# A change to a kernel

A Trainium2 kernel in Tile. Each change is traced through the code before it is run; then its result is given, and at the end why.

## The inputs

From the reference program:

~~~python
D_MODEL = 1024
BATCH = 1
SEQ = 1024
DEPTH = 1
MIX_WIDTH = D_MODEL
HEAD_DIM = 64
ATTN_WIDTH = MIX_WIDTH // 2
N_Q_HEADS = ATTN_WIDTH // HEAD_DIM
N_KV_HEADS = 2
KV_WIDTH = N_KV_HEADS * HEAD_DIM
TOK_WIDTH = MIX_WIDTH - ATTN_WIDTH
N_TOK_HEADS = TOK_WIDTH // HEAD_DIM
N_IN = ATTN_WIDTH + 2 * KV_WIDTH + 2 * TOK_WIDTH
CHUNK = 128
Q_BLOCK = 128
GRID_W = 64
ROPE_THETA = 10000.0
D_FF = 2816
CONV_W = 3
N_MOD = 6
EPS = 1e-6
SSM_D_INNER = D_MODEL
SSM_HEAD_DIM = 64
SSM_HEADS = SSM_D_INNER // SSM_HEAD_DIM
SSM_GROUPS = 4
SSM_STATE = 128
SSM_CONV = 4
SSM_CHUNK = 128
SSM_CONV_DIM = SSM_D_INNER + 2 * SSM_GROUPS * SSM_STATE
ATT_D = D_MODEL
ATT_HEAD_DIM = 64
ATT_HEADS = ATT_D // ATT_HEAD_DIM
ATT_BLOCK = 128
RMS_EPS = 1e-6
IN_SPLITS = (SSM_D_INNER, SSM_CONV_DIM, SSM_HEADS, ATT_D, ATT_D, ATT_D, ATT_HEADS, ATT_D, D_MODEL, D_MODEL)
IN_COLS = SSM_D_INNER + SSM_CONV_DIM + SSM_HEADS + 4 * ATT_D + ATT_HEADS + 2 * D_MODEL
_drawn_inputs = setup_inputs
def setup_inputs(seed=0):
    out = dict(first_inputs(seed))
    for name, value in second_inputs(seed + 1).items():
        if name != "x":
            out[name + "_2"] = value
    return out
def setup_inputs(seed=0):
    import zlib
    import numpy as np
    out = dict(_drawn_inputs(seed))
    spreads = {}
    factors = {'b_ada': 2.739,
     'g_norm1': 3.273,
     'g_q': 8.0,
     'g_k': 8.0,
     'g_tok_v': 6.277,
     'b_s': 8.0,
     'g_attn_out': 3.711,
     'g_tok_out': 4.104,
     'g_norm2': 3.174,
     'b_conv': 8.0,
     'conv_b_2': 2.815}
    for name, (base, spread) in spreads.items():
        noise = np.random.default_rng([zlib.crc32(name.encode()), seed]).standard_normal(out[name].shape)
        drawn = base * np.exp(spread * noise) if base else spread * noise
        out[name] = __import__('jax').numpy.asarray(drawn.astype(out[name].dtype))
    for name, factor in factors.items():
        out[name] = (out[name] * factor).astype(out[name].dtype)
    return out
~~~

## The kernel

This version passes the check below. Parts that the changes do not touch are left out, as marked.

~~~python
from contextlib import ExitStack, contextmanager
import concourse.bass as bass
import concourse.tile as tile
from concourse import mybir
F32 = mybir.dt.float32
F32R = mybir.dt.float32r
BF16 = mybir.dt.bfloat16
AF = mybir.ActivationFunctionType
ALU = mybir.AluOpType
AX = mybir.AxisListType
P = 128
BIG = 1.0e30
NF = 22
class Ctx:
# ... lines 15 to 22 left out
    def name(self, s):
        self.n += 1
        return f"{s}_{self.n}"
# ... lines 26 to 29 left out
    def pool(self, name, side="left", **tags):
        with self.tc.tile_pool(name=name, bufs=1, side=side, reuse_waits="tile") as p:
            old = dict(self.sb)
            self.sb.update({t: (p, n) for t, n in tags.items()})
            yield
            self.sb = {t: v for t, v in self.sb.items() if t not in tags}
            self.sb.update({t: v for t, v in old.items() if t in tags})
# ... lines 37 to 43 left out
    def t(self, tag, s, shape, dt=F32):
        p, n = self.sb[tag]
        return p.tile(list(shape), dt, name=self.name(s), tag=tag, bufs=n)
    def pg(self, s, shape=(P, 1024), dt=F32):
        return self.t("pg", s, shape, dt)
    def hp(self, s, shape=(P, 512), dt=F32):
        return self.t("hp", s, shape, dt)
    def ge(self, s, shape=(P, 512), dt=F32):
        return self.t("ge", s, shape, dt)
    def st(self, s, shape=(P, 16)):
        return self.const.tile(list(shape), F32, name=self.name(s), tag="st", bufs=24)
    def ps(self, tag, s, dt=F32, w=512):
        p, n = self.pp[tag]
        return p.tile([P, w], dt, name=self.name(s), tag=tag, bufs=n)
    def split(self, hi, lo, src, eng=None):
        i = self.nc.scalar.copy(hi, src)
        eng = eng or self.nc.vector
        eng.tensor_tensor(out=lo, in0=src, in1=hi.bitcast(F32), op=ALU.subtract)
        return i
    def after(self, ins, other):
        if other is not None:
            self.tc.add_manual_dep(ins.ins, other.ins.name, mybir.DependencyInfo(
                mybir.DependencyClass.NoSync, mybir.DependencyReason.DATA), reason="order")
    def rstd(self, ss, n, width, r=None, eps=1e-6):
        t = self.st("ms")
        r = self.st("rstd") if r is None else r
        self.nc.vector.tensor_scalar(out=t[:, :width], in0=ss, scalar1=1.0 / n, scalar2=eps,
                                     op0=ALU.mult, op1=ALU.add)
        self.nc.gpsimd.tensor_tensor(out=r[:, :width], in0=t[:, :width],
                                     in1=self.mhalf[:, :width], op=ALU.pow)
        return r[:, :width]
    def plan(self, specs):
        self.specs, self.at, self.ready = specs, 0, 0
        self.done = {}
        self.land, self.parts = {}, {}
        self.w_dma(0)
# ... lines 80 to 107 stand in the diff
            return his[k // per][:, k % per, :], los[k // per][:, k % per, :]
        self.parts[n] = part
        self.ready += 1
        if load:
            self.w_dma(n + 1)
    def weights(self, ahead=True):
        n = self.at
        self.at += 1
        while self.ready <= n + ahead and self.ready < len(self.specs):
            self.w_next()
        return self.parts.pop(n)
    def mm3(self, out, lhs, rhs, first, last, **kw):
# ... lines 120 to 123 left out
        self.last = mm(out, ll, rh, start=False, stop=last, **kw)
        return i
    def act(self, s, tag="act"):
        tiles = {}
# ... lines 128 to 133 left out
    def gemm_tok(self, out, act, w, i):
        s = slice(i % 4 * P, i % 4 * P + P)
# ... lines 136 to 138 left out
        self.done[self.chunk] = self.last
    def gemm_ch(self, out, act, w, b):
        for k in range(8):
            i = self.mm3(out, w(k), act(k, b), k == 0, k == 7)
            if k == 0 and self.lag and len(self.trail) >= self.lag:
                self.after(i, self.trail[-self.lag])
            if k % 2 and k < 7:
                yield 1.3
        self.done[self.chunk] = self.last
    def transpose_half(self, srcs, dst, scale, bias=None, tag="T", how="dve"):
        t = self.ps(tag, "tr")
        for j in range(4):
            self.nc.tensor.transpose(t[:, j * P:(j + 1) * P], srcs[j], self.ident)
        self.scale_split(t, dst, scale, bias, how)
    def scale_split(self, t, dst, scale, bias=None, how="dve"):
        nc = self.nc
        h, l = dst
        if how == "dve" and bias is None:
# ... lines 157 to 160 left out
        f = self.ge("trf")
        if how == "dve":
            nc.vector.tensor_scalar(out=f, in0=t, scalar1=scale, scalar2=bias,
                                    op0=ALU.mult, op1=ALU.add)
        elif bias is None:
# ... lines 166 to 169 left out
        eng = nc.gpsimd if how == "pool" else nc.vector
        eng.tensor_tensor(out=l, in0=f, in1=h.bitcast(F32), op=ALU.subtract)
    def sumsq(self, src, acc):
        junk = self.hp("junk", (P, 1024), BF16)
        n = src.shape[-1]
        self.nc.scalar.activation(junk[:, :n], src, AF.Square, accum_out=acc)
    def norm_tile(self, x, out):
        ss = self.st("ssn")
# ... lines 178 to 180 left out
    def to_act(self, xn, dst, b, scale, bias=None, tag="T"):
        for k in range(8):
            self.transpose_half([x[:, k * P:(k + 1) * P] for x in xn], dst(k, b),
                                scale[:, k:k + 1], None if bias is None else bias[:, k:k + 1],
                                tag, "act" if k % 2 and bias is not None else "dve")
            yield 0.44
    def bcast_row(self, dst, row):
        self.nc.sync.dma_start(dst, row.unsqueeze(0).to_broadcast([P, row.shape[0]]))
def interleave(main, *others):
    gens = [[g, t, 0.0] for g, t in others]
    done = 0.0
    for dt in main[0]:
        done += dt
        for g in gens:
            while g[0] is not None and g[2] / g[1] < done / main[1]:
                try:
                    g[2] += next(g[0])
                except StopIteration:
                    g[0] = None
    for g in gens:
        if g[0] is not None:
            drain(g[0])
def drain(gen):
    for _ in gen:
        pass
def chain(*gens):
    for g in gens:
        yield from g
def half(gen):
    done = 0.0
    while done < 5:
        dt = next(gen)
        done += dt
# ... lines 214 to 217 left out
def load_columns(cx, I):
    nc = cx.nc
    groups = [
        [("c", I["c"][0])],
        [("g_norm1", I["g_norm1"][0]), ("g_norm2", I["g_norm2"][0]),
         ("g_attn_out", I["g_attn_out"][0]), ("g_tok_out", I["g_tok_out"][0]),
         ("b_ada", I["b_ada"][0]), ("pre_norm_g_2", I["pre_norm_g_2"][0]),
         ("ssm_norm_g_2", I["ssm_norm_g_2"][0]),
         ("b_s", I["b_s"][0].rearrange("h p -> (h p)")), ("conv_b_2", I["conv_b_2"][0])],
        [("w_conv0", I["w_conv"][0, 0]), ("w_conv1", I["w_conv"][0, 1])],
        [("w_conv2", I["w_conv"][0, 2]), ("b_conv", I["b_conv"][0])],
        [("conv_w_2", I["conv_w_2"][0].rearrange("t c -> (t c)"))],
    ]
    cx.col = {}
    for gi, grp in enumerate(groups):
        rows = cx.ge("rows", (P, P))
        r = 0
        spans = []
        for nm, ap in grp:
            n = ap.shape[0] // P
            nc.scalar.dma_start(rows[r:r + n, :], ap.rearrange("(r p) -> r p", p=P))
            spans.append((nm, r, n))
            r += n
        t = cx.ps("T", "colT")
        nc.tensor.transpose(t[:, :r], rows[:r, :], cx.ident[:r, :r])
        cols = cx.keep([P, r], f"cols{gi}")
        nc.vector.tensor_copy(cols, t[:, :r])
        for nm, r0, n in spans:
            cx.col[nm] = cols[:, r0:r0 + n]
        yield
def first_layer(cx, I, specs, x4_scr):
    nc = cx.nc
    tt = nc.vector.tensor_tensor
    ts = nc.vector.tensor_scalar
    stt = nc.vector.scalar_tensor_tensor
    x = I["x"][0]
    w_ada = I["w_ada"][0]
    gt_scr = nc.dram_tensor("scr_gt", (2, 1024), F32, kind="Internal").ap()
    psum = ExitStack()
    psum.enter_context(cx.psum("ps1", S=2, T=3, V=1))
    setup(cx, I)
    columns = load_columns(cx, I)
    next(columns)
    sc = cx.keep([P, 8], "silu_c")
    nc.scalar.activation(sc, cx.col["c"], AF.Silu)
    next(columns)
    b_ada = cx.col["b_ada"]
    def ada(runs, eng):
        n = len(runs)
        acc.append(cx.hp("acc", (P, n, 512)))
        for k in range(8):
            wt = cx.ge("wada", (P, n, 512))
            for j, c in enumerate(runs):
# ... lines 271 to 273 left out
            else:
                eng.scalar_tensor_tensor(out=acc[-1], in0=wt, scalar=sc[:, k:k + 1],
                                         in1=acc[-1], op0=ALU.mult, op1=ALU.add)
            yield 0.6 * n
    acc = []
    def ada_cols(a, c0, out, gain=None):
        t = cx.ps("T", "modc")
# ... lines 281 to 283 left out
        tt(out=out, in0=t[:, 0:4], in1=b_ada[:, c0 // P:c0 // P + 4], op=ALU.add)
        if gain is not None:
            stt(out=out, in0=out, scalar=1.0, in1=gain, op0=ALU.add, op1=ALU.mult)
    def ada_row(a, c0, dst):
        row = cx.ge("gtrow")
        nc.sync.dma_start(row[:1], I["b_ada"][0:1, c0:c0 + 512])
        t = cx.ps("T", "modr")
        nc.tensor.matmul(t, cx.ones, a, start=True, stop=True)
        tt(out=row[:1], in0=t[:1], in1=row[:1], op=ALU.add)
# ... lines 293 to 335 left out
        pin(tt(out=sh1[:, r], in0=t[:, 0:2], in1=b_ada[:, r], op=ALU.add))
        tt(out=a1[:, r], in0=t[:, 2:4], in1=b_ada[:, 8 + 2 * q:10 + 2 * q], op=ALU.add)
# ... lines 338 to 346 left out
    wa, tiles = {}, {}
# ... lines 348 to 354 left out
    kv_first = cx.ps("S", "tok", w=1024)
    def x_next(k):
        tiles[k] = cx.ps("S", "tr", w=1024)[:, :512] if k % 4 == 3 else cx.ps("T", "tr")
# ... lines 358 to 385 left out
        for nm, mul in (("k", 1.0), ("q", 0.125)):
# ... lines 387 to 398 left out
    def later(n, fn, *args):
        pend.append([n, fn, args])
# ... lines 401 to 410 left out
        o = cx.ps("S", "tok", w=1024) if begun is None else begun
# ... lines 412 to 419 left out
    q_st, kk, vst = {}, {}, {}
    zu, at = {}, {}
    w_sT = {}
    def head_rms_rope(raw, nh, tab, b):
# ... lines 424 to 431 left out
        for blk in range(4):
            o = blk ^ 1
            tt(out=sq[:, :, :, blk * 16:blk * 16 + 16], in0=raw[:, :, :, o * 16:o * 16 + 16],
               in1=tb[:, :, 64 + blk * 16:80 + blk * 16].unsqueeze(2)
               .to_broadcast([P, 4, nh, 16]), op=ALU.mult)
        tt(out=raw, in0=raw, in1=tb[:, :, :64].unsqueeze(2).to_broadcast(shape), op=ALU.mult)
        tt(out=raw, in0=raw, in1=sq, op=ALU.add)
        rv = raw.rearrange("p a h d -> p (a h) d")
        tt(out=rv, in0=rv, in1=r.unsqueeze(2).to_broadcast([P, 4 * nh, 64]), op=ALU.mult)
    def transposes_r(dst, srcs):
        t = cx.ps("T", "trr", F32R)
        for j, s in enumerate(srcs):
            nc.tensor.transpose(t[:, j * P:(j + 1) * P], s, cx.identr)
        nc.scalar.copy(dst, t.bitcast(F32))
    def kv_half(w, b):
        if b == 0:
            for c in range(2):
                kk[c] = cx.pg("kk", dt=F32R)
                vst[c] = cx.pg("vst", (P, 4, 2, 128), F32R)
# ... lines 451 to 453 left out
        raw = cx.hp("kraw", (P, 4, 2, 64))
        nc.scalar.copy(raw.rearrange("p j h d -> p j (h d)"), o[:, :, :128])
        v = o[:, :, 128:].rearrange("p j (h d) -> p j h d", h=2)
        vd = vst[b].rearrange("p j h (s d) -> p j h s d", s=2)
        nc.scalar.copy(vd[:, :, :, 0], v)
        tt(out=vd[:, :, :, 1], in0=v, in1=vd[:, :, :, 0].bitcast(F32), op=ALU.subtract)
# ... lines 460 to 463 left out
        klo = cx.hp("klo", (P, 4, 2, 64), F32R)
        nc.scalar.copy(kh[:, :, :, 0, :], raw)
        nc.scalar.copy(kh[:, :, :, 1, :], raw)
        tt(out=klo, in0=raw, in1=kh[:, :, :, 0, :].bitcast(F32), op=ALU.subtract)
        s = slice(b * 512, b * 512 + 512)
        for c in range(2):
            later(3, transposes_r, kk[c][:, s],
                  [kh[:, j, c].rearrange("p a d -> p (a d)") for j in range(4)])
        later(3, transposes_r, kk["lo"][:, s],
              [klo[:, j].rearrange("p a d -> p (a d)") for j in range(4)])
    def q_half(c, w, b):
# ... lines 475 to 483 left out
        for e in range(2):
# ... lines 485 to 489 left out
            for h in range(0, 4, 2):
                later(3 + e, q_trans, c, b, e, h, qs)
    def q_trans(c, b, e, h, qs):
        t = cx.ps("T", "trr", F32R)
# ... lines 494 to 501 left out
    def load_ws(cc):
        ws = cx.ge("ws", (P, 4, P))
        nc.sync.dma_start(ws, I["w_s"][0, 4 * cc:4 * cc + 4].rearrange("h p q -> p h q"))
        w_sT[cc] = (cx.hp("wsh", dt=F32R), cx.hp("wsl", dt=F32R))
        def split():
            t = cx.ps("T", "wsT")
            for h in range(4):
                nc.tensor.transpose(t[:, h * P:(h + 1) * P], ws[:, h], cx.ident)
            cx.split(*w_sT[cc], t)
        later(2, split)
    def v_half(cc, w, b):
        o = yield from tok_half(w, hT, b)
        vp = cx.pg("v", (P, 2, 2, 256))
        vv = [vp[:, 0], vp[:, 1]]
        for e in range(2):
            nc.scalar.activation(vv[e].rearrange("p a d -> p (a d)"),
# ... lines 518 to 521 left out
        for v in vv:
            vr = v.rearrange("p a (h d) -> p (a h) d", d=64)
            sq = cx.ge("vsq", (P, 8, 64))
            nc.scalar.activation(sq, vr, AF.Square)
            s = cx.st("vss")
            nc.vector.tensor_reduce(out=s[:, :8], in_=sq, axis=AX.X, op=ALU.add)
            r = cx.rstd(s[:, :8], 64.0, 8)
            tt(out=vr, in0=vr, in1=r.unsqueeze(2).to_broadcast([P, 8, 64]), op=ALU.mult)
            tt(out=vr, in0=vr, in1=gv_row.unsqueeze(1).to_broadcast([P, 8, 64]), op=ALU.mult)
            vh = cx.hp("vh", (P, 2, 256), F32R)
            nc.scalar.copy(vh, v)
            vl = cx.hp("vl", (P, 2, 256), F32R)
            tt(out=vl, in0=v, in1=vh.bitcast(F32), op=ALU.subtract)
            vs.append((vh, vl))
# ... lines 536 to 540 left out
    def mix(cc, b, vs, h):
        wh, wl = (w[:, h * P:(h + 1) * P] for w in w_sT[cc])
        s = slice(h * 64, h * 64 + 64)
        o = cx.ps("V", "mix")[:, :256]
        for e, (vh, vl) in enumerate(vs):
            cx.mm3(o[:, e * 128:e * 128 + 128], (wh, wl), (vh[:, :, s], vl[:, :, s]), True,
                   True)
        u = zu[cc, b][:, :, s]
        stt(out=u, in0=o.rearrange("p (a d) -> p a d", d=64),
            scalar=cx.col["b_s"][:, 4 * cc + h:4 * cc + h + 1], in1=u,
            op0=ALU.add, op1=ALU.mult)
    def z_pair(cc):
        wv, wu = cx.weights(False), cx.weights(False)
        load_ws(cc)
        for b in range(2):
            vs = yield from v_half(cc, wv, b)
            yield from u_half(cc, wu, b)
            for h in range(4):
                later(1 + h, mix, cc, b, vs, h)
        if cc == 0:
            cx.w_next()
    def modulation():
        for c in (2048, 2560, 3072, 3584, 4096, 4608, 5120, 5632):
            yield from ada((c,), nc.vector)
            a = acc.pop()[:, 0]
            r = slice(4 * (c // 512 % 2), 4 * (c // 512 % 2) + 4)
            if c // 1024 == 3:
                later(4, ada_cols, a, c, sh2[:, r])
            elif c // 1024 == 4:
                later(4, ada_cols, a, c, a2[:, r], cx.col["g_norm2"][:, r])
            else:
                row = int(c > 4096)
                later(4, ada_row, a, c, gt_scr[row:row + 1, c % 1024:c % 1024 + 512])
    def first_half():
# ... lines 575 to 579 left out
        for dt in q_half(0, w_q, 0):
            for k in range(2 * n, 2 * n + 2):
                t = cx.ps("T", "tr")
# ... lines 583 to 586 left out
        drain(columns)
        yield from kv_half(w_kv, 1)
        yield from q_half(0, w_q, 1)
    drain(first_half())
# ... lines 591 to 595 left out
    steps = [(hf, c, pr, sub, e) for hf in range(2) for c in range(2) for pr in range(2)
             for sub in range(2) for e in range(2)]
    st = {}
    def scores(n, j):
        if n >= len(steps):
            return
        hf, c, pr, sub, e = steps[n]
        h = 4 * c + 2 * pr + e
        kr = slice(c * 64, c * 64 + 64)
        if j == 0:
            st[n] = {"p": [], "rs": cx.st("rs")}
        o = hf * 512 + sub * 256 + j * P
        qs = slice(o, o + P)
        S = cx.ps("S", "S", w=1024)
        for half in range(2):
            s = slice(half * 512, half * 512 + 512)
            nc.tensor.matmul(S[:, s], q_st[h][:, qs], kk[c][:, s], start=True, stop=False)
            nc.tensor.matmul(S[:, s], q_st[h][kr, qs], kk["lo"][kr, s], start=False, stop=True)
        nm = cx.st("nm")
        nc.vector.tensor_reduce(out=nm[:, 0:1], in_=S, axis=AX.X, op=ALU.max, negate=True)
        pt = cx.pg("prob")
# ... lines 617 to 664 stand in the diff
            nc.tensor.transpose(t[:, j * P:(j + 1) * P], pair["oT"][:, j * P:(j + 1) * P],
                                cx.ident)
        if pr == 0 and sub == 0:
            at[c, hf] = cx.pg("at", (P, 4, 256))
        dst = at[c, hf][:, 2 * sub:2 * sub + 2, pr * 128:pr * 128 + 128]
        tt(out=dst.rearrange("p a (h d) -> p a h d", d=64),
           in0=t[:, :256].rearrange("p (a h d) -> p a h d", a=2, d=64),
           in1=rv.unsqueeze(3).to_broadcast([P, 2, 2, 64]), op=ALU.mult)
    def out_norm(parts, b, k0, gain):
        s = cx.st("oss")
        junk = cx.hp("junk", (P, 1024), BF16)
        for c in range(2):
            for j in range(4):
                nc.scalar.activation(junk[:, :256], parts[c, b][:, j], AF.Square,
                                     accum_out=s[:, 4 * c + j:4 * c + j + 1])
                yield 0.4
        tt(out=s[:, :4], in0=s[:, :4], in1=s[:, 4:8], op=ALU.add)
        r = cx.rstd(s[:, :4], 512.0, 4)
        for c in range(2):
            v = parts[c, b]
            nc.gpsimd.tensor_tensor(out=v, in0=v, in1=r.unsqueeze(2).to_broadcast([P, 4, 256]),
                                    op=ALU.mult)
            yield 0.5
        yield 5
        for k in range(4):
            v = parts[k // 2, b]
            e = slice(k % 2 * P, k % 2 * P + P)
            cx.transpose_half([v[:, j, e] for j in range(4)], mT(k0 + k, b),
                              gain[:, k:k + 1], how="pool")
            yield 1
# ... lines 695 to 702 stand in the diff
        yield from out_norm(at, 0, 0, cx.col["g_attn_out"])
        while at_done[0] < 26:
            yield 1.0
        load_x2(0)
    at_done = [0]
    def counted():
        for dt in attention():
            at_done[0] += dt < 1
            yield dt
    x2 = []
    def load_x2(b):
        for i in range(4 * b, 4 * b + 4):
            t = cx.pg("x2")
            nc.sync.dma_start(t, x[i * P:(i + 1) * P, :])
            x2.append(t)
    interleave((chain(q_last(), z_pair(0), z_pair(1)), 106.0), (modulation(), 60.0))
    flush()
    for j in range(2):
        scores(0, j)
# ... lines 722 to 734 stand in the diff
        for j in range(4):
            cx.norm_tile(x2[4 * b + j], xn[b][j])
    def out_first():
        for b in range(2):
            for n in range(2):
                if b == 0:
                    ws.append(cx.weights(False))
# ... lines 742 to 750 left out
    for n in range(2):
        drain(out_half(2 + n, ws[n], 0))
# ... lines 753 to 762 left out
    GRP = 2
    w_down = I["w_down"][0]
# ... lines 765 to 767 left out
    cx.bcast_row(gt2, gt_scr[1])
    def down_w(m):
        hi = cx.pg("wdh", dt=F32R)
        lo = []
        for j in range(2):
            s = slice(j * 512, j * 512 + 512)
            f = cx.ge("wdf")
            nc.sync.dma_start(f, w_down[m * P:(m + 1) * P, s])
            nc.gpsimd.tensor_tensor(out=f, in0=f, in1=gt2[:, s], op=ALU.mult)
            lo.append(cx.hp("wdl", dt=F32R))
            cx.split(hi[:, s], lo[j], f)
        return hi, lo
    def down(gs, dws, after=None):
        for i in range(8):
            r = slice(i * P, i * P + P)
            for j in range(2):
                s = slice(j * 512, j * 512 + 512)
                o = cx.ps("T", "dn")
                for e, ((gh, gl), (wh, wl)) in enumerate(zip(gs, dws)):
                    cx.mm3(o, (gh[:, r], gl[:, r]), (wh[:, s], wl[j]), e == 0,
                           e == len(gs) - 1)
                tt(out=x2[i][:, s], in0=o, in1=x2[i][:, s], op=ALU.add)
            if after is not None:
                after(i)
            yield 2.6
    def up_tile(m, part):
        w = cx.weights(m > 0)
        c = m + NF * part
        S = cx.ps("S", "up", w=1024)
# ... lines 797 to 800 left out
        nc.scalar.activation(y, S, AF.Identity, scale=wc[1][:, c:c + 1], bias=bc[:, c:c + 1])
        stt(out=y[:, 1:], in0=S[:, :1023], scalar=wc[0][:, c:c + 1], in1=y[:, 1:],
            op0=ALU.mult, op1=ALU.add)
        stt(out=y[:, :1023], in0=S[:, 1:], scalar=wc[2][:, c:c + 1], in1=y[:, :1023],
            op0=ALU.mult, op1=ALU.add)
        return y
    def run(gen):
        while True:
            try:
                next(gen)
            except StopIteration as e:
                return e.value
    pend_down, gs, dws = None, [], []
    for m in range(NF):
        ups = [up_tile(m, part) for part in range(2)]
        if m == 0:
            for u in ups:
                drain(half(u))
            drain(cx.to_act(xn[1], h2T, 1, a2, sh2))
        ya = run(ups[0])
        if m == 0:
            cx.w_next()
        nc.scalar.activation(ya, ya, AF.Silu)
        if pend_down is not None:
            drain(down(*pend_down))
            pend_down = None
        yb = run(ups[1])
        if m == 0:
            cx.w_next()
        tt(out=ya, in0=ya, in1=yb, op=ALU.mult)
        gs.append((cx.pg("gh", dt=F32R), cx.pg("gl", dt=F32R)))
        cx.split(*gs[-1], ya)
        dws.append(down_w(m))
        if len(gs) == GRP:
            pend_down, gs, dws = (gs, dws), [], []
    gf = cx.pg("g_final")
    cx.bcast_row(gf, I["g_final"])
    h3T = cx.act("h3")
    xn = []
    pre = cx.col["pre_norm_g_2"]
    cx.rfin = cx.keep([P, 8], "rfin")
    def finish(i):
        s1 = cx.st("ssf")
        t = x2[i]
# ... lines 845 to 847 left out
        cx.sumsq(t, s1[:, 1:2])
        r = cx.rfin[:, i:i + 1]
        cx.rstd(s1[:, 0:1], 1024.0, 1, r)
        tt(out=s1[:, 2:3], in0=r, in1=r, op=ALU.mult)
        tt(out=s1[:, 2:3], in0=s1[:, 2:3], in1=s1[:, 1:2], op=ALU.mult)
        r2 = cx.rstd(s1[:, 2:3], 1024.0, 1)
        xn.append(cx.pg("xn"))
        ts(out=xn[i], in0=t, scalar1=r, scalar2=r2, op0=ALU.mult, op1=ALU.mult)
    def first_tokens():
        yield from cx.to_act(xn[:4], h3T, 0, pre, tag="S")
    n = 0
    conv = None
    for dt in down(*pend_down, after=finish):
        n += 1
        if n == 4:
            conv = first_tokens()
        if n >= 7:
            for _ in range(2):
                next(conv)
    drain(conv)
    psum.close()
    return h3T, cx.to_act(xn[4:], h3T, 1, pre, tag="S")
Z_SSM, XS, BM, CM, DT = 0, 1024, 2048, 2560, 3072
QO, KO, VO, FO, ZA, GS, GA = 3088, 4112, 5136, 6160, 6176, 7200, 8224
def second_tasks():
    tasks = []
    for g in range(4):
        tasks += [("x0", XS + g * 256, g), ("x1", XS + g * 256 + P, g), ("B", BM + g * P, g),
                  ("C", CM + g * P, g), ("z0", Z_SSM + g * 256, g),
                  ("z1", Z_SSM + g * 256 + P, g)]
    gates = [("gate", c0 + m * P, (gi, m)) for gi, c0 in enumerate((GS, GA)) for m in range(8)]
    for p in range(8):
        tasks += gates[2 * p - 2 + (p > 5):2 * p + (p > 4) + (p > 5)] if p else []
        tasks += [("q", QO + p * P, p), ("k", KO + p * P, p), ("v", VO + p * P, p),
                  ("za", ZA + p * P, p)]
    return tasks
def second_layer(cx, I, hT, late, scr, out):
    nc = cx.nc
    tt = nc.vector.tensor_tensor
# ... lines 887 to 889 left out
    halves = [slice(0, 512), slice(512, 1024)]
    psum = ExitStack()
    psum.enter_context(cx.psum("ps2", S=3, T=2, V=1, G=2))
# ... lines 893 to 900 left out
    cx.bcast_row(dskip, I["d_skip_2"][0])
    cx.bcast_row(abc, I["a_log_2"][0])
    cx.bcast_row(bias2[:, :16], I["dt_bias_2"][0])
    cx.bcast_row(bias2[:, 16:], I["fgate_b_2"][0])
    nc.scalar.activation(abc, abc, AF.Exp)
    def steps():
        land = cx.ge("wdt", (P, 8, 48))
        nc.vector.memset(land, 0.0)
        for c0, o in ((DT, 0), (FO, 32)):
            nc.sync.dma_start(land[:, :, o:o + 16],
                              I["w_in_2"][0][:, c0:c0 + 16].rearrange("(k p) c -> p k c", p=P))
        wh, wl = cx.hp("wdth", (P, 8, 48), F32R), cx.hp("wdtl", (P, 8, 48), F32R)
        cx.split(wh, wl, land)
        raw = cx.pg("dtraw")
        yield 0
        for b in range(2):
            o = cx.ps("G", "dt")
            yield from cx.gemm_ch(o[:48], hT, lambda k: (wh[:, k], wl[:, k]), b)
# ... lines 919 to 921 left out
        t = cx.ps("T", "dtT")
        for c in range(8):
            nc.tensor.transpose(t[:, c * 48:c * 48 + 48], raw[:48, c * P:(c + 1) * P],
                                cx.ident[:48, :48])
        tv = t[:, :384].rearrange("p (c w) -> p w c", w=48)
        y = cx.hp("dty", (P, 32, 8))
        bb = bias2.unsqueeze(2)
        tt(out=y[:, :16], in0=tv[:, 0:16], in1=bb[:, :16].to_broadcast([P, 16, 8]), op=ALU.add)
        stt(out=y[:, 16:], in0=tv[:, 32:48], scalar=-1.0,
            in1=bb[:, 16:].to_broadcast([P, 16, 8]), op0=ALU.mult, op1=ALU.subtract)
        yield 3
        u, s = cx.hp("dtu", (P, 32, 8)), cx.hp("dts", (P, 32, 8))
        s2, pl = cx.hp("dts2", (P, 32, 8)), cx.hp("dtp", (P, 32, 8))
        stt(out=u, in0=y, scalar=-1.0, in1=y, op0=ALU.mult, op1=ALU.max)
        nc.scalar.activation(u, u, AF.Exp, scale=-1.0)
        ts(out=s, in0=u, scalar1=2.0, scalar2=None, op0=ALU.add)
        nc.vector.reciprocal(s, s)
        tt(out=s, in0=s, in1=u, op=ALU.mult)
        tt(out=s2, in0=s, in1=s, op=ALU.mult)
        ts(out=pl, in0=s2, scalar1=1.0 / 19.0, scalar2=None, op0=ALU.mult)
        for n in (17, 15, 13, 11, 9, 7, 5, 3):
            stt(out=pl, in0=pl, scalar=1.0 / n, in1=s2, op0=ALU.add, op1=ALU.mult)
        stt(out=pl, in0=pl, scalar=1.0, in1=s, op0=ALU.add, op1=ALU.mult)
        ts(out=y, in0=y, scalar1=0.0, scalar2=None, op0=ALU.max)
        stt(out=y, in0=pl, scalar=2.0, in1=y, op0=ALU.mult, op1=ALU.add)
        nc.vector.tensor_copy(dt, y[:, :16])
        da = cx.hp("da", (P, P))
        dav = da.rearrange("p (h c) -> p h c", c=8)
        stt(out=dav, in0=dt, scalar=-1.0, in1=abc.unsqueeze(2).to_broadcast([P, 16, 8]),
            op0=ALU.mult, op1=ALU.mult)
        yield 14
        t = cx.ps("T", "cs")
# ... lines 954 to 957 left out
        rows = cx.ge("csrow", (P, 2, P))
        nc.vector.tensor_copy(rows[:, 0], t[:, 256:384])
        nc.sync.dma_start(scr["da"], rows[:, 0])
# ... lines 961 to 963 left out
        tt(out=fl(dte), in0=t[:, 128:256], in1=fl(dacs), op=ALU.subtract)
        nc.scalar.activation(fl(dte), fl(dte), AF.Exp)
        tt(out=dte, in0=dte, in1=dt, op=ALU.mult)
        sp = y[:, 16:]
        pre = cx.hp("lfpre", (P, 16, 8))
        nc.vector.memset(pre[:, :, 0], 0.0)
        for c in range(1, 8):
            tt(out=pre[:, :, c], in0=pre[:, :, c - 1], in1=sp[:, :, c - 1], op=ALU.add)
        yield 4
        t = cx.ps("T", "fc")
        nc.tensor.matmul(t[:, :128], fl(sp), cx.tri, start=True, stop=False)
        nc.tensor.matmul(t[:, :128], fl(pre), cx.ones, start=False, stop=True)
        ts(out=rows[:, 1], in0=t[:, :128], scalar1=-1.0, scalar2=None, op0=ALU.mult)
        nc.sync.dma_start(scr["fc"], rows[:, 1])
        yield 2
    Gs = [{} for _ in range(4)]
    As = [{} for _ in range(8)]
    def silu_half(raw, y):
        nc.scalar.activation(raw, y, AF.Tanh)
        stt(out=y, in0=raw, scalar=1.0, in1=y, op0=ALU.add, op1=ALU.mult)
    def conv_body(g, nm, ci):
        def body(w):
# ... lines 986 to 994 left out
            for j in (2, 1, 0):
                d = 3 - j
                stt(out=y[:, d:], in0=raw[:, :1024 - d], scalar=tap(j), in1=y[:, d:],
                    op0=ALU.mult, op1=ALU.add)
# ... lines 999 to 1002 left out
            if nm == "x1":
                xs = [G.pop("x0"), G.pop("x1")]
                G["xs"] = [cx.pg("xs", (P, 4, 256)) for _ in range(2)]
                for q in range(4):
                    t = cx.ps("T", "xT")
                    for j in range(2):
                        c = 2 * q + j
                        for e in range(2):
                            o = (2 * j + e) * P
                            nc.tensor.transpose(t[:, o:o + P], xs[e][:, c * P:(c + 1) * P],
                                                cx.ident)
# ... lines 1014 to 1017 left out
            if nm == "B":
                G["Bt"] = cx.pg("Bt", (P, 8, P))
                for b in range(2):
                    t = cx.ps("T", "BT")
                    for j in range(4):
                        c = 4 * b + j
                        nc.tensor.transpose(t[:, j * P:(j + 1) * P], y[:, c * P:(c + 1) * P],
                                            cx.ident)
# ... lines 1026 to 1029 left out
    def zs_body(g, e):
        def body(w):
            G = Gs[g]
            if e == 0:
                G["z"] = [cx.pg("zs", (P, 4, 256)) for _ in range(2)]
            raws = []
            for b in range(2):
                o = cx.ps("G", "zs")
                yield from cx.gemm_ch(o, hT, w, b)
                raws.append(cx.ge("zraw"))
                nc.scalar.mul(raws[b], o, 0.5)
                yield 1.3
            for b in range(2):
                t = cx.ps("T", "zT")
                for j in range(4):
                    nc.tensor.transpose(t[:, j * P:(j + 1) * P], raws[b][:, j * P:(j + 1) * P],
                                        cx.ident)
                th = cx.ge("zth")
# ... lines 1048 to 1076 left out
                cb = cx.ps("T", "cb")
# ... lines 1078 to 1092 left out
                    stp = cx.ps("S", "st")
# ... lines 1094 to 1102 left out
                Y = cx.ps("V", "Y")
# ... lines 1104 to 1129 left out
                t = cx.ps("T", "yT")
# ... lines 1131 to 1173 left out
            t = cx.ps("T", "vT")
# ... lines 1175 to 1198 left out
    def att(p):
        A = As[p]
# ... lines 1201 to 1206 left out
        todo = [(b, e) for b in range(4) for e in range(2)]
        st = {}
        def scores(n, j):
            if n >= len(todo):
                return
            b, e = todo[n]
            if j == 0:
                st[n] = {"p": [], "rs": cx.st("rs")}
            q, kk, kl, fc = A["q"][e], A["kk"][e], A["kl"], fcs[e]
            kr = slice(e * 64, e * 64 + 64)
            i = 2 * b + j
            qs = slice(i * P, i * P + P)
            W = (i + 1) * P
            pt = cx.pg("prob")
            nc.gpsimd.tensor_tensor(out=pt[:, qs], in0=fc[:, qs], in1=cx.pos_q, op=ALU.add)
            m = cx.st("m")
            top = BIG
            mi = 0
            for n0 in reversed(range(0, W, 512)):
                n1 = min(W, n0 + 512)
                S = cx.ps("S", "S")
                o = S[:, :n1 - n0]
                nc.tensor.matmul(o, q[:, qs], kk[:, n0:n1], start=True, stop=False)
                nc.tensor.matmul(o, q[kr, qs], kl[kr, n0:n1], start=False, stop=True)
                parts = [(n0, n1, fc)] if n1 < W else [(i * P, W, pt), (n0, i * P, fc)]
                for a, z, x in parts:
                    if a == z:
                        continue
                    nc.vector.tensor_tensor_reduce(
                        out=pt[:, a:z], in0=x[:, a:z], in1=S[:, a - n0:z - n0], scale=1.0,
                        scalar=top, op0=ALU.add, op1=ALU.min, accum_out=m[:, mi:mi + 1])
                    top = m[:, mi:mi + 1]
                    mi += 1
            nc.scalar.activation(pt[:, :W], pt[:, :W], AF.Exp, bias=top, scale=-1.0,
                                 accum_out=st[n]["rs"][:, j:j + 1])
            st[n]["p"].append(pt)
# ... lines 1243 to 1245 left out
        pair = {}
        for n, (b, e) in enumerate(todo):
            cur = st[n]
            parts = {}
            o = cx.ps("V", "o")
            def tr(kp):
                t = cx.ps("T", "pT")
                blocks = [(kt, j) for kt in (2 * kp, 2 * kp + 1) for j in range(2)
                          if kt <= 2 * b + j]
                for x, (kt, j) in enumerate(blocks):
                    nc.tensor.transpose(t[:, x * P:(x + 1) * P],
                                        cur["p"][j][:, kt * P:(kt + 1) * P], cx.ident)
                w = len(blocks) * P
                ph, pl = cx.hp("ph", dt=F32R), cx.hp("pl", dt=F32R)
                cx.split(ph[:, :w], pl[:, :w], t[:, :w])
                parts[kp] = (ph, pl, w)
            def pv(kp):
                ph, pl, w = parts.pop(kp)
                for x in range(2):
                    kt = 2 * kp + x
                    s = slice(x * 256, min(w, x * 256 + 256))
                    d = o[:, 256 - (s.stop - s.start):256]
                    vv = A["v"][kt // 4][:, kt % 4, e]
                    nc.tensor.matmul(d, vv, ph[:, s], start=kt == 0, stop=False)
                    m = nc.tensor.matmul(d, vv, pl[:, s], start=False, stop=kt == 2 * b + 1)
                cx.trail.append(m)
# ... lines 1272 to 1283 left out
            if e == 0:
                pair = {"oT": cx.hp("oT", (P, 256)), "rinv": cx.st("rinv")}
            rv = pair["rinv"][:, :4].rearrange("p (a h) -> p a h", h=2)
# ... lines 1287 to 1292 left out
            if e == 1:
                t = cx.ps("T", "oTT")
# ... lines 1295 to 1298 left out
                tt(out=ya.rearrange("p (a h d) -> p a h d", a=2, d=64),
                   in0=t[:, :256].rearrange("p (a h d) -> p a h d", a=2, d=64),
                   in1=rv.unsqueeze(3).to_broadcast([P, 2, 2, 64]), op=ALU.mult)
                t = cx.ps("T", "yaT")
                for j in range(2):
                    nc.tensor.transpose(t[:, j * P:(j + 1) * P], ya[:, j * P:(j + 1) * P],
                                        cx.ident)
                y3 = cx.hp("ya3", (P, 256))
                s = slice(b * 256, b * 256 + 256)
# ... lines 1308 to 1311 left out
    def ssm_body(m):
        def body(w):
            for b in range(2):
                f = cx.ge("gs")
# ... lines 1316 to 1345 left out
    todo = [(kind, what) for kind, _, what in second_tasks()] + [("ssm", m) for m in range(8)]
    ends = {(kind, what): n + 1 for n, (kind, what) in enumerate(todo)}
    marks = [ends["z1", g] for g in range(4)] + [ends["za", p] for p in range(8)] + [len(todo)]
    done = [2]
    def until(mark):
        post = iter(())
        while done[0] < mark:
            kind, what = todo[done[0]]
# ... lines 1354 to 1363 left out
            done[0] += 1
        yield from post
    dts = steps()
    ws = [cx.weights(False), cx.weights(False)]
    first = [make["x%d" % e](0)(ws[e]) for e in range(2)]
    next(dts)
    for g in first:
        drain(half(g))
    for _ in range(4):
        next(late)
    drain(half(dts))
    drain(late)
    for g in first:
        drain(half(g))
        cx.w_next()
    drain(half(dts))
    next(first[0], 0)
    cx.lag = 0
    interleave((until(marks[0]), 43.0), (chain(delayed(first[1], 1.0), dts), 32.0))
    for n in range(12):
        rest = until(marks[n + 1])
        if n == 11:
# ... lines 1386 to 1388 left out
            rest = chain(rest, split_T(yaT, 0, range(7)))
        main = ssd(n) if n < 4 else att(n - 4)
        span = 17.0 if n < 4 else 30.0
        interleave((main, span), (rest, 10.5 * (marks[n + 1] - done[0])))
# ... lines 1393 to 1397 left out
    def branch(m, w, b):
        t1, t2 = cx.ge("t1"), cx.ge("t2")
# ... lines 1400 to 1402 left out
        drain(cx.gemm_ch(o, yaT, w, b))
        tt(out=t2, in0=o, in1=t2, op=ALU.mult)
        tt(out=t2, in0=t1, in1=t2, op=ALU.add)
        cx.split(*mT(m, b), t2)
    ws = [cx.weights(False), cx.weights(False)]
    drain(split_T(yaT, 0, [7]))
    for m in range(2):
        branch(m, ws[m], 0)
    drain(split_T(yaT, 1))
# ... lines 1412 to 1419 left out
    cx.bcast_row(pgain, I["post_norm_g_2"][0])
    os_ = [cx.pg("o2") for _ in range(8)]
    sso = cx.keep([P, 32], "sso")
    res = []
    for n in range(4):
        w = cx.weights()
        s = slice(n * 256, n * 256 + 256)
        for i in range(8):
# ... lines 1428 to 1431 left out
            if n == 2:
                res.append(cx.pg("x4"))
                nc.sync.dma_start(res[i], x4_scr[i * P:(i + 1) * P, :])
                nc.scalar.activation(res[i], res[i], AF.Copy, scale=cx.rfin[:, i:i + 1])
            if n == 3:
                ss = cx.st("ss")
                nc.vector.tensor_reduce(out=ss[:, 0:1], in_=sso[:, 4 * i:4 * i + 4], axis=AX.X,
                                        op=ALU.add)
                r = cx.rstd(ss[:, 0:1], 1024.0, 1)
                for h in halves:
                    stt(out=os_[i][:, h], in0=os_[i][:, h], scalar=r, in1=res[i][:, h],
                        op0=ALU.mult, op1=ALU.add)
                    nc.sync.dma_start(out[i * P:(i + 1) * P, h], os_[i][:, h])
    psum.close()
_INS = ["x", "c", "w_ada", "b_ada", "g_norm1", "w_in", "g_q", "g_k", "g_tok_v", "w_s", "b_s",
        "g_attn_out", "g_tok_out", "w_out", "g_norm2", "w_up", "w_conv", "b_conv", "w_down",
        "g_final", "pre_norm_g_2", "w_in_2", "conv_w_2", "conv_b_2", "dt_bias_2", "a_log_2",
        "d_skip_2", "ssm_norm_g_2", "fgate_b_2", "w_branch_ssm_2", "w_branch_att_2", "w_out_2",
        "post_norm_g_2"]
def shape_constants():
# ... lines 1452 to 1454 left out
    consts = np.concatenate([np.eye(P, dtype=np.float32), tri, neg_s, -neg_s.T], axis=1)
# ... lines 1456 to 1463 left out
def setup(cx, I):
    nc = cx.nc
    k = cx.keep([P, 512], "consts")
    nc.scalar.dma_start(k, I["consts"])
    cx.ident, cx.tri = k[:, 0:128], k[:, 128:256]
    cx.neg_s, cx.pos_q = k[:, 256:384], k[:, 384:512]
    cx.identr = cx.keep([P, P], "identr", F32R)
    nc.vector.tensor_copy(cx.identr, cx.ident)
    cx.ones = cx.keep([P, P], "ones")
    nc.vector.memset(cx.ones, 1.0)
    cx.mhalf = cx.keep([P, 16], "mhalf")
    nc.vector.memset(cx.mhalf, -0.5)
def scratch(nc):
    d = lambda n, s: nc.dram_tensor(n, s, F32, kind="Internal").ap()
    return {"x4": d("scr_x4", (1024, 1024)), "da": d("scr_da", (P, P)), "fc": d("scr_fc", (P, P)),
            "ys": d("scr_ys", (1024, 1024)), "ya": d("scr_ya", (1024, 1024)),
            "t1": d("scr_t1", (1024, 1024)),
            "g0": d("scr_g0", (1024, 1024)), "g1": d("scr_g1", (1024, 1024))}
# ... lines 1482 to 1504 stand in the diff
    import numpy as _np
    import concourse.bacc as _bacc
    import concourse.tile as _tile
    from concourse import mybir as _mybir
    from concourse.bass_utils import run_bass_kernel_spmd as _run
    nc = _bacc.Bacc("TRN2", target_bir_lowering=False, num_devices=1)
    arrays, args = {}, {}
    given = {name: _np.ascontiguousarray(inputs[name]) for name in _INS}
    given.update(shape_constants())
    for name, a in given.items():
        arrays[f"in_{name}_dram"] = a
        args[name] = nc.dram_tensor(f"in_{name}_dram", a.shape, _mybir.dt.from_np(a.dtype),
# ... lines 1517 to 1523 left out
~~~

## The check

Each version is built for the chip and then run in the instruction-level simulator with its race detector on. The run must end, and the outputs must be finite and agree with the reference within bounds. A version can fail by a data race, a semaphore race, a deadlock, NaN or inf, wrong values, a read of memory that it has not written, or a refusal by the build. The simulator fills memory that was never written with NaN and refuses most reads of bytes that still belong to an earlier tile. Tile gives a tile its slot at its first write; tiles of one tag take their slots in the order in which the code first writes them, while other ready work may be reordered; a deadlock over slots is found when the kernel is built. The race detector takes semaphore waits and drains, with what follows from them, as order. Queue order serves between TensorE's matmuls and transposes, except in the row-tile case below; on another engine it does not order a compute instruction's write after an earlier compute instruction's read, whatever the distance. It also counts as data races, when nothing orders them, two engines on one PSUM bank and 32-partition quadrant, reads included; two matmuls from different row tiles of one tiling mode into one bank and quadrant; and two Pool instructions in which different Q7 cores both read or both write the same 16 partitions, the cores being counted from each operand's start partition. A wait on an engine's compute instruction covers its earlier compute instructions. Most reads of SBUF or PSUM bytes last written under another tensor's name are refused, padding included.

## Change 1, to the kernel above

~~~diff
--- before.py
+++ after.py
@@ -80,28 +80,25 @@
     def w_dma(self, n):
         if n >= len(self.specs) or n < self.ready or n in self.land:
             return
-        w, c0, width = self.specs[n][:3]
+        w, c0, width, _ = self.specs[n]
         per = 1024 // width
         self.land[n] = []
         for k in range(0, 8, per):
-            t = self.t("wl", "land", (P, per, width))
+            self.land[n].append(self.t("wp", "wlo", (P, per, width), F32R))
+            t = self.land[n][-1].bitcast(F32)
             self.nc.sync.dma_start(t, w[k * P:(k + per) * P, c0:c0 + width]
                                    .rearrange("(k p) c -> p k c", p=P))
-            self.land[n].append(t)
     def w_next(self, eng=None, load=True):
         n = self.ready
         if n >= len(self.specs):
             return
         self.w_dma(n)
-        _, _, width, tag, mul = self.specs[n]
+        _, _, width, tag = self.specs[n]
         per = 1024 // width
-        his, los = [], []
-        for t in self.land.pop(n):
-            if mul is not None:
-                self.nc.gpsimd.tensor_tensor(out=t, in0=t, in1=mul(per), op=ALU.mult)
+        his, los = [], self.land.pop(n)
+        for t in los:
             his.append(self.t(tag, "wh", (P, per, width), F32R))
-            los.append(self.t(tag, "wlo", (P, per, width), F32R))
-            i = self.split(his[-1], los[-1], t, eng)
+            i = self.split(his[-1], t, t.bitcast(F32), eng)
             self.after(i, self.done.get(n - 2))
         def part(k, n=n):
             self.chunk = n
@@ -617,48 +614,57 @@
         nc.scalar.activation(pt, S, AF.Exp, bias=nm[:, 0:1], accum_out=st[n]["rs"][:, j:j + 1])
         st[n]["p"].append(pt)
     def attention():
-        pair = {}
-        for n, (hf, c, pr, sub, e) in enumerate(steps):
-            cur = st[n]
-            parts = {}
-            o = cx.ps("V", "o")[:, :256]
-            def tr(kp):
-                t = cx.ps("T", "pT")
-                for x in range(2):
-                    for j in range(2):
-                        kt = 2 * kp + x
-                        nc.tensor.transpose(t[:, (2 * x + j) * P:(2 * x + j + 1) * P],
-                                            cur["p"][j][:, kt * P:(kt + 1) * P], cx.ident)
-                parts[kp] = (cx.hp("ph", dt=F32R), cx.hp("pl", dt=F32R))
-                cx.split(*parts[kp], t)
-            def pv(kp):
-                ph, pl = parts.pop(kp)
-                for x in range(2):
+        pair, acc_o, parts = {}, {}, {}
+        def tr(n, kp):
+            t = cx.ps("T", "pT")
+            for x in range(2):
+                for j in range(2):
                     kt = 2 * kp + x
-                    s = slice(x * 256, x * 256 + 256)
-                    vv = vst[kt // 4][:, kt % 4, c]
-                    nc.tensor.matmul(o, vv, ph[:, s], start=kt == 0, stop=False)
-                    nc.tensor.matmul(o, vv, pl[:, s], start=False, stop=kt == 7)
-            for kp in range(4):
-                tr(kp)
-                if kp >= 1:
-                    pv(kp - 1)
-                if kp % 2 == 1:
-                    scores(n + 1, kp // 2)
-                yield 1.25
-            pv(3)
+                    nc.tensor.transpose(t[:, (2 * x + j) * P:(2 * x + j + 1) * P],
+                                        st[n]["p"][j][:, kt * P:(kt + 1) * P], cx.ident)
+            parts[n, kp] = (cx.hp("ph", dt=F32R), cx.hp("pl", dt=F32R))
+            cx.split(*parts[n, kp], t)
+        def pv(n, kp):
+            c = steps[n][1]
+            if kp == 0:
+                acc_o[n] = cx.ps("V", "o")[:, :256]
+            o = acc_o[n]
+            ph, pl = parts.pop((n, kp))
+            for x in range(2):
+                kt = 2 * kp + x
+                s = slice(x * 256, x * 256 + 256)
+                vv = vst[kt // 4][:, kt % 4, c]
+                nc.tensor.matmul(o, vv, ph[:, s], start=kt == 0, stop=False)
+                nc.tensor.matmul(o, vv, pl[:, s], start=False, stop=kt == 7)
+            if kp == 3:
+                done(n)
+        def done(n):
+            hf, c, pr, sub, e = steps[n]
+            o = acc_o.pop(n)
             if e == 0:
-                pair = {"oT": cx.hp("oT", (P, 256)), "rinv": cx.st("rinv")}
+                pair.update(oT=cx.hp("oT", (P, 256)), rinv=cx.st("rinv"))
             rv = pair["rinv"][:, :4].rearrange("p (a h) -> p a h", h=2)
-            nc.vector.reciprocal(rv[:, :, e], cur["rs"][:, :2])
+            nc.vector.reciprocal(rv[:, :, e], st[n]["rs"][:, :2])
             lo = cx.hp("olo", (P, 256))
             nc.scalar.copy(lo[:64], o[64:])
             tt(out=pair["oT"][e * 64:e * 64 + 64], in0=o[:64], in1=lo[:64], op=ALU.add)
             st.pop(n)
             if e == 1:
-                later(2, head_pair, hf, c, pr, sub, pair, rv)
+                later(2, head_pair, hf, c, pr, sub, dict(pair), rv)
             tick()
+        todo = []
+        for n in range(len(steps)):
+            for kp in range(4):
+                tr(n, kp)
+                todo.append((n, kp))
+                if len(todo) > 4:
+                    pv(*todo.pop(0))
+                if kp % 2 == 1:
+                    scores(n + 1, kp // 2)
+                yield 1.25
             yield 0.4
+        for a in todo:
+            pv(*a)
     def head_pair(hf, c, pr, sub, pair, rv):
         t = cx.ps("T", "oTT")
         for j in range(2):
@@ -695,8 +701,6 @@
     def side():
         for b in range(2):
             yield from out_norm(zu, b, 4, cx.col["g_tok_out"])
-        cx.gt1 = cx.pg("gt1")
-        cx.bcast_row(cx.gt1, gt_scr[0])
         cx.w_next()
         while at_done[0] < 17:
             yield 1.0
@@ -722,13 +726,17 @@
     interleave((counted(), 172.0), (side(), 70.0))
     flush()
     h2T = cx.act("h2")
+    gt1 = cx.pg("gt1")
+    cx.bcast_row(gt1, gt_scr[0])
     load_x2(1)
     def out_half(n, w, b):
         s = slice(n * 256, n * 256 + 256)
         o = yield from tok_half(w, mT, b)
         for j in range(4):
             i = 4 * b + j
-            tt(out=x2[i][:, s], in0=o[:, j * 256:j * 256 + 256], in1=x2[i][:, s], op=ALU.add)
+            f = cx.hp("og", (P, 256))
+            tt(out=f, in0=o[:, j * 256:j * 256 + 256], in1=gt1[:, s], op=ALU.mult)
+            nc.gpsimd.tensor_tensor(out=x2[i][:, s], in0=f, in1=x2[i][:, s], op=ALU.add)
     xn = {}
     def norm2(b):
         xn[b] = [cx.pg("xn") for _ in range(4)]
@@ -1482,23 +1490,20 @@
 def weight_order(cx, I):
     w_in, w_in2 = I["w_in"][0], I["w_in_2"][0]
     cols = [512, 0, 256, 1280, 768, 1536, 1024]
-    order = [(w_in, c, 256, "pg" if n % 2 else "wp", None) for n, c in enumerate(cols)]
-    def gated(c):
-        return lambda per: cx.gt1[:, c:c + 256].unsqueeze(1).to_broadcast([P, per, 256])
-    order += [(I["w_out"][0], c, 256, "pg" if c % 512 else "wp", gated(c))
-              for c in range(0, 1024, 256)]
-    order += [(I["w_up"][0], (m + NF * part) * P, P, "wp", None) for m in range(NF)
+    order = [(w_in, c, 256, "pg" if n % 2 else "wp") for n, c in enumerate(cols)]
+    order += [(I["w_out"][0], c, 256, "pg" if c % 512 else "wp") for c in range(0, 1024, 256)]
+    order += [(I["w_up"][0], (m + NF * part) * P, P, "wp") for m in range(NF)
               for part in range(2)]
-    order += [(w_in2, c, P, "wp", None) for _, c, _ in second_tasks()]
-    order += [(I[n][0], m * P, P, "wp", None) for n in ("w_branch_ssm_2", "w_branch_att_2")
+    order += [(w_in2, c, P, "wp") for _, c, _ in second_tasks()]
+    order += [(I[n][0], m * P, P, "wp") for n in ("w_branch_ssm_2", "w_branch_att_2")
               for m in range(8)]
-    return order + [(I["w_out_2"][0], c, 256, "wp" if c % 512 else "pg", None)
+    return order + [(I["w_out_2"][0], c, 256, "wp" if c % 512 else "pg")
                     for c in range(0, 1024, 256)]
 def both_layers(tc, I, out):
     with ExitStack() as es:
         cx = Ctx(tc, es)
         scr = scratch(cx.nc)
-        with cx.pool("all", act=32, wl=2, wp=4, pg=23, hp=7, ge=3):
+        with cx.pool("all", act=32, wp=6, pg=21, hp=9, ge=5):
             h3T, late = first_layer(cx, I, weight_order(cx, I), scr["x4"])
             second_layer(cx, I, h3T, late, scr, out[0])
 def kernel(**inputs):
~~~

### Trace

1. The diff in order.
   - `w_dma`: the landing tile is now the `wlo` tile itself, F32R in tag `wp`, filled through `bitcast(F32)`. Tag `wl` is gone.
   - `w_next`: the Pool multiply is removed, `hi` is taken from `tag`, and the low part is written in place.
   - `attention`: `tr` and `pv` become functions of `(n, kp)`, a `todo` list delays `pv`, and the end of a step becomes `done(n)`. Tags `hp`, `T` and `V` are used.
   - `side`: the `gt1` load is removed. It reappears after `h2T` as a `pg` tile.
   - `out_half`: a new `og` tile in `hp`, a Vector multiply from PSUM, then a Pool add.
   - `weight_order`: four-field specs.
   - Pool counts: `wl` 2 to 0, `wp` 4 to 6, `pg` 23 to 21, `hp` 7 to 9, `ge` 3 to 5.

2. Space. `wp` and `pg` slots are 4 KiB; the printed `hp` and `ge` shapes are 2 KiB.
   - Before, without `act`: 8 + 16 + 92 + 14 + 6 = 136 KiB.
   - After: 24 + 84 + 18 + 10 = 136 KiB. The total does not grow.

3. In-place low part. Does `self.split(his[-1], t, t.bitcast(F32), eng)` read something overwritten?
   - `scalar.copy(hi, src)` reads the landed bytes first, then the subtract reads `src` and `hi` and writes the same addresses of the same tile.
   - Tile orders the copy's read before the write because both touch `t`. The subtract reads each element at the address it writes, with identical patterns.
   - DMA writes F32 bytes with no cast, and the matmul reads only what the F32R subtract wrote. This holds.

4. `wp` slots, six of them. Can the landing stall forever?
   - A 256-wide chunk with `tag` `wp` holds 2 + 2; with `pg` it holds 2. Chunks 3 and 4 in `z_pair(0)` hold 2 + 4 = 6, so `land(5)` waits for chunk 3.
   - Chunk 3's matmuls in `v_half` write no later `wp` tile, so they can run and release it.
   - The 128-wide chunks hold 2 each plus one landing, 5 of 6; the `hi` of chunk n+2 takes the sixth and `land(n+3)` waits for chunk n. That wait ends as well.
   - `w_out` chunks 7 (4 slots) and 8 (2 slots) fill the six, and `land(9)` waits on readers that need no `wp`. The exact calls in some hidden lines are not shown.

5. `side` starts `out_norm(at, 0, ...)` at `at_done` 17. Is `head_pair` of step 15 written in the code by then?
   - `todo` delays `done(15)` to step 16, kp 3. If `later(2, ...)` fires on its second tick, `head_pair` follows in `done(16)`, at step 17, kp 3.
   - `side` has used 26.4 + 11 = 37.4 when main stands at 17 × 5.4 = 91.8. After kp 0, 1, 2 of step 17 the side targets are 37.87, 38.38 and 38.89.
   - That emits the squares of `at[0, 0]` for j = 0 to 3 only. The late part is `at[1, 0]`, j = 2 and 3, which comes after kp 3. The margin is thin but sufficient.

6. `pg`, 21 slots. At the start of attention the count is `q_st` 8, `kk` 3, `vst` 2, `zu` 4, so 17, plus four `prob`, making 21.
   - `at[0, 0]` takes one slot, leaving three for `prob`. `scores(n+1, 1)` comes after `tr(n, 3)`, which frees step n's pair, so three suffice. `zu` of b = 0 is also freed by `side`.

7. `hp` slots in the new attention, nine. The lines: `parts[n, kp] = (cx.hp("ph", ...), cx.hp("pl", ...))`, `if len(todo) > 4: pv(*todo.pop(0))`.
   - n = 0, kp 0 to 3: four pairs, 8 tiles, no `pv`.
   - n = 1, kp 0: `tr(1, 0)` wants tiles 9 and 10. `pv(0, 0)` stands later in the code, but it needs only `V`, which is free, so it runs, releases two, and `pl` gets its slot. Eight are held afterwards.
   - kp 1 and 2 repeat this with `pv(0, 1)` and `pv(0, 2)`.
   - kp 3: `tr(1, 3)` gets its slots as `pv(0, 3)` releases its pair. Held now: pairs (1, 0) to (1, 3), 8 of 9 slots.

8. `done(0)` at that point. The suspicion is whether it can evacuate `V` with one free `hp` slot.
   - `nc.scalar.copy(lo[:64], o[64:])` is the first write of `olo`: slot 9.
   - `tt(out=pair["oT"][...], in0=o[:64], in1=lo[:64], ...)` is the first write of `oT`: a tenth tile. `olo` is not released before this same instruction has read it.
   - Another slot must come from a pair of step 1. Its only readers after the split are in `pv(1, kp)`, and `pv(1, 0)` first writes `acc_o[1] = cx.ps("V", "o")`.
   - `psum("ps1", S=2, T=3, V=1)` gives `V` one buffer, held by `acc_o[0]` until that `tt` has read `o[:64]`.
   - Cycle: `oT` waits for an `hp` slot, the slot for `pv(1, 0)`, that for the `V` slot, and the `V` slot for the write of `oT`.

9. Does order offer a way out? First writes within `hp` go in code order, and `tr(1, 3)` is coded before `done(0)`, so the eight pair tiles come first. A `junk` tile of `side` only takes more slots. No printed line opens another `hp` pool around attention; a few lines before it are left out.
   - For e = 1 the sum is the same: 8 pair tiles, `oT` of the pair still live, `olo` a tenth. The old code held at most two pairs plus `oT` and `olo`, within its seven slots.

10. `out_half`: `og` is SBUF, the Vector multiply has one PSUM input, and the Pool add touches SBUF only. `gt1` is loaded from `gt_scr[0]`, whose rows came from `ada_row` long before. Nothing illegal shows.

11. Ranking. The weight landing, `pg` count and `at` timing close. The `hp` and `V` cycle arises at the first `done`, on every schedule that keeps first-write order, and it is met when slots are assigned in the build. The forecast is a deadlock over slots before any simulation.

Verdict before the run: it deadlocks (chance of passing: 5 in 100).

### Result

The version deadlocked.

~~~text
DeadlockException: Deadlock detected!
Tile wlo_1252_5650 (needed by I-5651, InstDMACopy from kernel.py::89) is waiting for a slot of tag 'wp' of pool 'all' (bufs=6); all of that tag's slots are held by wh_764_3855, wh_765_3858, wlo_385_2183, wlo_386_2185, wlo_766_3861, wlo_767_3863.
Tile o_500_2953 (needed by I-2954, InstMatmult from kernel.py::637) is waiting for a slot of tag 'V' of pool 'ps1' (bufs=1); all of that tag's slots are held by o_475_2866.
Tile oT_491_2929 (needed by I-2934, InstTensorTensor from kernel.py::650) is waiting for a slot of tag 'hp' of pool 'all' (bufs=9); all of that tag's slots are held by olo_493_2932, ph_473_2862, ph_477_2877, ph_486_2907, ph_489_2921, pl_474_2863, pl_478_2878, pl_487_2908, pl_490_2922.
Tile pT_511_2994 (needed by I-2995, InstMatmult from kernel.py::623) is waiting for a slot of tag 'T' of pool 'ps1' (bufs=3); all of that tag's slots are held by pT_497_2944, pT_501_2958, pT_508_2981.
Tile prob_528_3055 (needed by I-3056, InstActivation from kernel.py::614) is waiting for a slot of tag 'pg' of pool 'all' (bufs=21); all of that tag's slots are held by kk_129_499, kk_131_501, kl_133_503, prob_482_2893, prob_496_2942, prob_507_2979, prob_517_3018, q_st_141_552, q_st_142_553, q_st_143_554, q_st_144_555, q_st_228_1109, q_st_229_1110, q_st_230_1111, q_st_231_1112, vst_130_500, vst_132_502, zu_333_1826, zu_382_2175, zu_419_2482, zu_439_2741.
Tile S_555_3142 (needed by I-3143, InstMatmult from kernel.py::609) is waiting for a slot of tag 'S' of pool 'ps1' (bufs=2); all of that tag's slots are held by S_526_3048, S_540_3094.
If the tiles on a line above must be live at the same time, raise bufs= for their tag or give some of them another tag.
  line 1525, in kernel: with _tile.TileContext(nc) as tc:
~~~

## Trying a fix

Steps 7 to 9 found this: the `hp` line's nine holders are four `ph`, four `pl` and `olo_493`; `oT_491` is the tenth tile, and `o_500` waits for `V` behind `o_475`. A repair can let `done` run with at most three pairs held; the `todo` bound sets that without more space.

~~~diff
--- before.py
+++ after.py
@@ -658,5 +658,5 @@
                 tr(n, kp)
                 todo.append((n, kp))
-                if len(todo) > 4:
+                if len(todo) > 3:
                     pv(*todo.pop(0))
                 if kp % 2 == 1:
~~~

`done(n)` now stands after `tr(n + 1, 2)`: three pairs are six tiles, and `olo`, the new `oT` and an older `oT` awaiting `head_pair` make nine, an exact fit. A fourth pair can wait for `pv(n + 1, 0)`, since `V` is free by then. `head_pair` moves earlier, which helps step 5, and space stays at 136 KiB. The risk is a second fault hidden behind the first, chiefly 21 `pg` slots in later phases with left-out lines. Chance of passing: 68 in 100.

The patched version was refused by the build.

~~~text
DOES NOT COMPILE: [INTERNAL_ERROR] [NCC_INLA001] Unhandled exception with message: === BIR verification failed ===
Reason: Instruction output is consumed by FP32r matmult I-310 but is not rounded to FP32r
Instruction: I-151
Opcode: DMACopy
Instruction Source: (DMACopy: I-151)Source Kernel "kernel:"File "kernel.py",line 89
Output index: 0
Argument AP:
Access Pattern: [[1024,128],[256,4],[1,256]]
Offset: 0
Memory Location: {wlo_40_150}@SB<0,138208>(128x4096)#Internal DebugInfo: <wlo_40_150||[128, 4, 256]>
[cut]
~~~

### A second try, on top of the first

The first try's fault is gone: slots are assigned and the verifier now shows a fault that the deadlock hid. `I-151`, the DMA of `w_dma`, writes `wlo_40_150`, which FP32r matmul `I-310` reads. The DMA leaves raw F32 bytes, and `bitcast(F32)` changes only the view. The later subtract rounds, but the verifier refuses this unrounded writer of that location, against step 3. Landing in the `wlo` tile set it off, for every chunk. The landing needs its own F32 tile, so `wl` and separate `wlo` tiles return, as do the counts that paid for them: `pg` again holds both parts of some chunks, so 21 is doubtful. With `wl=2, wp=4, pg=23`, the old 136 KiB leaves `hp=7, ge=3`. Seven `hp` slots hold two pairs, two `oT` and `olo`, so the `todo` bound becomes 2, still one deeper than before.

~~~diff
--- before.py
+++ after.py
@@ -85,6 +85,6 @@
         self.land[n] = []
         for k in range(0, 8, per):
-            self.land[n].append(self.t("wp", "wlo", (P, per, width), F32R))
-            t = self.land[n][-1].bitcast(F32)
+            t = self.t("wl", "land", (P, per, width))
+            self.land[n].append(t)
             self.nc.sync.dma_start(t, w[k * P:(k + per) * P, c0:c0 + width]
                                    .rearrange("(k p) c -> p k c", p=P))
@@ -96,8 +96,9 @@
         _, _, width, tag = self.specs[n]
         per = 1024 // width
-        his, los = [], self.land.pop(n)
-        for t in los:
+        his, los = [], []
+        for t in self.land.pop(n):
             his.append(self.t(tag, "wh", (P, per, width), F32R))
-            i = self.split(his[-1], t, t.bitcast(F32), eng)
+            los.append(self.t(tag, "wlo", (P, per, width), F32R))
+            i = self.split(his[-1], los[-1], t, eng)
             self.after(i, self.done.get(n - 2))
         def part(k, n=n):
@@ -658,5 +659,5 @@
                 tr(n, kp)
                 todo.append((n, kp))
-                if len(todo) > 3:
+                if len(todo) > 2:
                     pv(*todo.pop(0))
                 if kp % 2 == 1:
@@ -1504,5 +1505,5 @@
         cx = Ctx(tc, es)
         scr = scratch(cx.nc)
-        with cx.pool("all", act=32, wp=6, pg=21, hp=9, ge=5):
+        with cx.pool("all", act=32, wl=2, wp=4, pg=23, hp=7, ge=3):
             h3T, late = first_layer(cx, I, weight_order(cx, I), scr["x4"])
             second_layer(cx, I, h3T, late, scr, out[0])
~~~

`w_dma` now writes no tile that an FP32r matmul reads; `split` writes `wh` and `wlo` as F32R. Pools and weight tags equal those of the passing kernel, so the total stays 136 KiB. `done(n)` stands after `tr(n + 1, 1)`: four pair tiles, `olo` and two `oT` fill seven exactly. A third pair finds `V` free for `pv(n + 1, 0)`. The remaining risk is the new `gt1` place and `og` among left-out lines. Chance of passing: 84 in 100.

The patched version passed the check.

The run confirms the patched version as a whole in the simulator; it was not run on a chip. The patch cures both faults. It gives up the shared landing tile, the new pool counts and two of the four delayed pairs, and keeps the later `gt1` load and the multiply in `out_half`. No run tested a bound of 3 with separate landing tiles, or any hunk of the second try alone.

## Why change 1 failed

The deciding rule is slot allocation at first write, in code order within a tag, against the printed counts. Before the change, `pv(3)` stood ahead of the step's `olo` and `oT`, with no pair of the next step written yet.

The second fault falls under the build's own rule: for a load from a kernel input like this one, an output that an FP32r matmul consumes must be rounded to FP32r. The separate F32 landing tile kept the DMA off such tiles.

On a chip. The build stops while the instructions are being ordered, so no program exists and nothing reaches a chip.

The trace in hindsight. The forecast was right. Step 8 decided it, built on the slot count in step 7.

Step 3 ended with "This holds" and step 11 counted the weight landing as closed. For the order of reads and writes that is sound, but the second build refused the DMA as an unrounded producer, so the version had a second fault that the trace missed.

Step 6's count of 17 held `pg` slots plus four `prob` agrees with the list printed, and step 4's `w_out` count, four slots for chunk 7 and two for chunk 8, with the `wp` line.

Step 5 rested on left-out lines for how `later` and `tick` count, and step 9 on the left-out lines before attention. The message settles the latter as far as `hp` goes: no other holder or pool appears. The timing in step 5 stays untested at the delay it was traced for; the patched version passed with a shorter one.

To carry over. When a software pipeline is deepened, count per tag every tile written before the delayed consumer, including the tiles the consumer's own evacuation first writes. Then check whether freeing any of them needs a slot, such as the one `V` buffer here, which that evacuation still holds. When a tile that an FP32r matmul reads is reused for another purpose, check whether each instruction writing it rounds to FP32r, a DMA from a kernel input such as `w_dma`'s included.
